# Transformer decoder layer with memory cross-attention and a routed mixture of experts

A Trainium2 kernel in Tile, and a series of changes to it. Each change is traced through the code, then its result is given.

The kernel runs one decoder layer over 512 tokens of width 1024: gated attention and a spatial branch, cross-attention to a memory, then 64 routed experts and one shared expert. Most matmuls work on float32r high and low parts through `mm3`, into eight PSUM banks shared by three tags. The expert loop has N = 65 blocks, the 64 experts and one overflow block; turn n multiplies block n up while block n-1 is multiplied down and scattered by an accumulating indirect DMA into one of two DRAM accumulators. `accs[0]` is seeded with `ALPHA` times the residual and `accs[1]` with the shared expert's output, while weights stream through the rotating slots of `Ring`. `X` takes `accs[1]` in the last turn and `accs[0]` after the loop, and is normalised into `out`; the accumulators are pool tiles like the SBUF buffers, so tracked dependencies become the semaphore waits between engines and queues.

## The inputs

The reference program's inputs, by name, type and shape:

~~~text
x: float32 [1, 512, 1024]
mem: float32 [1, 256, 1024]
ln_in_g: float32 [1024]
ln_in_b: float32 [1024]
w_in: float32 [1, 1024, 7168]
b_in: float32 [1, 7168]
ln_v_g: float32 [1, 1024]
ln_v_b: float32 [1, 1024]
w_spatial: float32 [1, 8, 128, 128]
b_spatial: float32 [1, 8, 128]
w_out: float32 [1, 1024, 1024]
ln1_g: float32 [1, 1024]
ln1_b: float32 [1, 1024]
w_mem_q: float32 [1, 1024, 512]
w_mem_kv: float32 [1, 1024, 1024]
w_mem_o: float32 [1, 512, 1024]
ln2_g: float32 [1, 1024]
ln2_b: float32 [1, 1024]
w_router: float32 [1, 1024, 64]
router_bias: float32 [1, 64]
w_exp_gate: float32 [1, 64, 1024, 256]
w_exp_up: float32 [1, 64, 1024, 256]
w_exp_down: float32 [1, 64, 256, 1024]
w_sh_gate: float32 [1, 1024, 256]
w_sh_up: float32 [1, 1024, 256]
w_sh_down: float32 [1, 256, 1024]
ln3_g: float32 [1, 1024]
ln3_b: float32 [1, 1024]
~~~

## The kernel

This version passes the check below.

~~~python
from contextlib import ExitStack
from itertools import chain
import concourse.bass as bass
import concourse.tile as tile
from concourse import mybir
from concourse.masks import make_identity
from concourse._compat import with_exitstack
FT = mybir.dt.float32
FR = mybir.dt.float32r
BF = mybir.dt.bfloat16
I32 = mybir.dt.int32
AF = mybir.ActivationFunctionType
OP = mybir.AluOpType
PSUM = bass.MemoryType.PSUM
DRAM = bass.MemoryType.DRAM
T = 512
D = 1024
KC = 8
NCH = 4
H = 8
MH = 4
ML = 256
NE = 64
EH = 256
ALPHA = 2.0 ** 0.25
EPS = 1e-5
SCALE = 128.0 ** -0.5
NEG = -1e30
RA, RP, RX = 3, 7, 10
XT = ("x01", "x23", "t01")
@with_exitstack
def decoder_layer(ctx: ExitStack, tc: tile.TileContext, I, out, dbg=None):
    nc = tc.nc
    dbg = dbg or {}
    cp = ctx.enter_context(tc.tile_pool(name="cp", bufs=1, reuse_waits="tile"))
    wq = ctx.enter_context(tc.tile_pool(name="wq", bufs=4, reuse_waits="tile"))
    pp = ctx.enter_context(tc.tile_pool(name="pp", bufs=1, space=PSUM))
    dp = ctx.enter_context(tc.tile_pool(name="dp", bufs=1, space=DRAM))
    sm = ctx.enter_context(tc.tile_pool(name="sm", bufs=4, reuse_waits="tile"))
    wr = ctx.enter_context(tc.tile_pool(name="wr", bufs=1, reuse_waits="tile"))
    ring = Ring(wr, 4)
    xx = ctx.enter_context(tc.tile_pool(name="xx", bufs=1, reuse_waits="tile"))
    xp_ctx = ctx.enter_context(ExitStack())
    xp = xp_ctx.enter_context(tc.tile_pool(name="xp", bufs=1, reuse_waits="tile"))
    x2d = dp.tile([T, D], FT, name="x2d")
    accs = [dp.tile([T, D], FT, name="acc%d" % i) for i in range(2)]
    x2dv = x2d.rearrange("(c t) d -> t c d", t=128)
    accv = [a.rearrange("(c t) d -> t c d", t=128) for a in accs]
    def row_pair(name, tag):
        t = xx.tile([128, 2, D], FT, name=name, tag=tag)
        return [t[:, i] for i in range(2)]
    def accps(i=None):
        return pp.tile([128, 512], FT, name="acc", tag="a", bufs=4)
    def trps():
        return pp.tile([128, 512], FT, name="trp", tag="b", bufs=2)
    def zps():
        return pp.tile([128, 512], FT, name="zp", tag="c", bufs=2)
    idf = cp.tile([128, 128], FT, name="idf")
    make_identity(nc, idf)
    mhalf = cp.tile([128, 1], FT, name="mhalf")
    nc.vector.memset(mhalf, -0.5)
    def bcast(src, n):
        return bass.AP(tensor=src.tensor, offset=src.offset, ap=[[0, 128], [1, n]])
    def split(hi, lo, src):
        return nc.scalar.copy(hi, src), nc.vector.tensor_sub(lo, src, hi.bitcast(FT))
    def mm3(ps, s, m, start, stop):
        nc.tensor.matmul(ps, s[0], m[0], start=start, stop=False)
        nc.tensor.matmul(ps, s[0], m[1], start=False, stop=False)
        nc.tensor.matmul(ps, s[1], m[0], start=False, stop=stop)
    def wpieces(view, K, N):
        per = min(K, 2048 // N)
        kk = max(1, 1024 // N)
        raw = []
        for k0 in range(0, K, per):
            raw.append(ring.tile([128, per, N]))
            nc.sync.dma_start(raw[-1], view[:, k0:k0 + per])
        for k0, r in zip(range(0, K, per), raw):
            for k1 in range(0, per, kk):
                hi = wq.tile([128, kk, N], FR, name="whi", tag="h")
                lo = wq.tile([128, kk, N], FR, name="wlo", tag="l")
                split(hi, lo, r[:, k1:k1 + kk])
                for j in range(kk):
                    yield k0 + k1 + j, (hi[:, j], lo[:, j])
    def resident(view, K, N):
        return [w for _, w in wpieces(view, K, N)]
    def ln_load(g, b):
        gt, bt = row_pair("ln", "t01")
        nc.sync.dma_start(gt, bcast(g, D))
        nc.sync.dma_start(bt, bcast(b, D))
        return gt, bt
    def centred(dst, src, g):
        st = sm.tile([128, 2, 6], FT, name="st", tag="st")
        for j in range(2):
            nc.vector.bn_stats(st[:, j], src[:, j * 512:(j + 1) * 512])
        mv = sm.tile([128, 2], FT, name="mv", tag="mv")
        nc.vector.bn_aggr(mv, st)
        rs = sm.tile([128, 1], FT, name="rs", tag="rs")
        nc.vector.tensor_scalar(rs, mv[:, 1:2], EPS, None, op0=OP.add)
        nc.gpsimd.tensor_tensor(rs, rs, mhalf, op=OP.pow)
        nc.vector.scalar_tensor_tensor(dst, src, mv[:, 0:1], g, op0=OP.subtract, op1=OP.mult)
        return rs
    def layer_norm(dst, src, gb):
        rs = centred(dst, src, gb[0])
        nc.vector.scalar_tensor_tensor(dst, dst, rs, gb[1], op0=OP.mult, op1=OP.add)
    xTh = xp.tile([128, KC, T], FR, name="xTh", tag="xTh")
    xTl = xp.tile([128, KC, T], FR, name="xTl", tag="xTl")
    X = row_pair("X01", "x01") + row_pair("X23", "x23")
    def residual(c, n0, ps, sums):
        sl = X[c][:, n0:n0 + 512]
        nc.vector.scalar_tensor_tensor(sl, sl, ALPHA, ps, op0=OP.mult, op1=OP.add,
                                       accum_out=sums[:, c, n0 // 512:n0 // 512 + 1])
    def norm_in(c, gb, junk):
        nm = sm.tile([128, 1], FT, name="nm", tag="nm")
        nc.scalar.activation(junk, X[c], AF.Identity, accum_out=nm)
        nc.vector.tensor_scalar(nm, nm, -1.0 / D, None, op0=OP.mult)
        return norm_tail(c, nm, gb, junk)
    def residual_norm(c, sums, gb, junk):
        nm = sm.tile([128, 1], FT, name="nm", tag="nm")
        nc.vector.tensor_scalar(nm, sums[:, c, 0:1], sums[:, c, 1:2], -1.0 / D, op0=OP.add, op1=OP.mult)
        return norm_tail(c, nm, gb, junk)
    def norm_tail(c, nm, gb, junk):
        sq = sm.tile([128, 1], FT, name="sq", tag="sq")
        nc.scalar.activation(junk, X[c], AF.Square, bias=nm, accum_out=sq)
        nc.vector.tensor_scalar(sq, sq, 1.0 / D, EPS, op0=OP.mult, op1=OP.add)
        nc.gpsimd.tensor_tensor(sq, sq, mhalf, op=OP.pow)
        nc.vector.scalar_tensor_tensor(X[c], X[c], nm, gb[0], op0=OP.add, op1=OP.mult)
        if gb[1] is None:
            return sq
        return nc.vector.scalar_tensor_tensor(X[c], X[c], sq, gb[1], op0=OP.mult, op1=OP.add)
    def xs(k, c):
        return xTh[:, k, c * 128:(c + 1) * 128], xTl[:, k, c * 128:(c + 1) * 128]
    def xm(k):
        return xTh[:, k], xTl[:, k]
    def transpose_split(hi, lo, src, c):
        sv = src.rearrange("t (p k) -> t k p", k=KC)
        for k0 in range(0, KC, 4):
            ps = trps().rearrange("p (k t) -> p k t", k=4)
            for k in range(4):
                nc.tensor.transpose(ps[:, k], sv[:, k0 + k], idf)
            sl = (slice(None), slice(k0, k0 + 4), slice(c * 128, (c + 1) * 128))
            last = split(hi[sl], lo[sl], ps)
        return last
    Kf = xx.tile([128, MH, ML], FT, name="Kf", tag="t2")
    Vf = xx.tile([128, 2, 512], FT, name="Vf", tag="t3")
    xv = I["x"][0].rearrange("(c t) d -> t c d", t=128)
    with tc.tile_pool(name="pk", bufs=1, reuse_waits="tile") as pk:
        mth = pk.tile([128, KC, ML], FR, name="mth")
        mtl = pk.tile([128, KC, ML], FR, name="mtl")
        mts = []
        w_kv = I["w_mem_kv"][0].rearrange("(p k) n -> p k n", k=KC)
        for c in range(2):
            mt = pk.tile([128, D], FT, name="mt", tag="mt", bufs=2)
            nc.sync.dma_start(mt, I["mem"][0, c * 128:(c + 1) * 128])
            mts.append(mt)
        for c in range(2):
            on_act, on_dve = transpose_split(mth, mtl, mts[c], c)
        wk = wpieces(w_kv[:, :, 0:512], KC, 512)
        with tc.issue_after(on_act.ins), tc.issue_after(on_dve.ins):
            w0 = next(wk)
        for c in range(NCH):
            nc.sync.dma_start(X[c], xv[:, c])
        gb = ln_load(I["ln_in_g"], I["ln_in_b"])
        junk = pk.tile([128, D], FT, name="junk")
        brow = pk.tile([56, 128], FT, name="brow")
        acc = [accps() for _ in range(MH)]
        for k, w in chain([w0], wk):
            if k == 4:
                nc.sync.dma_start(brow, I["b_in"][0].rearrange("(j p) -> j p", p=128))
            for j in range(MH):
                js = slice(j * 128, (j + 1) * 128)
                mm3(acc[j][:, 0:ML], (w[0][:, js], w[1][:, js]), (mth[:, k], mtl[:, k]), k == 0, k == KC - 1)
        for j in range(MH):
            nc.scalar.copy(Kf[:, j], acc[j][:, 0:ML])
        bps = zps()
        nc.tensor.transpose(bps[:, 0:56], brow, idf[0:56, 0:56])
        bcol = cp.tile([128, 56], FT, name="bcol")
        nc.vector.tensor_copy(bcol, bps[:, 0:56])
        for c in range(NCH):
            norm_in(c, gb, junk)
            transpose_split(xTh, xTl, X[c], c)
        acc = [accps() for _ in range(2)]
        for k, w in wpieces(w_kv[:, :, 512:1024], KC, 512):
            for c in range(2):
                cs = slice(c * 128, (c + 1) * 128)
                mm3(acc[c], (mth[:, k, cs], mtl[:, k, cs]), w, k == 0, k == KC - 1)
        for c in range(2):
            nc.scalar.copy(Vf[:, c], acc[c])
    w_in = I["w_in"][0].rearrange("(p k) n -> p k n", k=KC)
    def proj_tok(view, N, evac):
        acc = [accps() for _ in range(NCH)]
        for k, w in wpieces(view, KC, N):
            for c in range(NCH):
                mm3(acc[c][:, 0:N], xs(k, c), w, k == 0, k == KC - 1)
        for c in range(NCH):
            evac(c, acc[c][:, 0:N])
    def proj_feat(view, N, evac):
        nb = N // 128
        acc = [accps() for _ in range(nb)]
        for k, w in wpieces(view, KC, N):
            for j in range(nb):
                s = (w[0][:, j * 128:(j + 1) * 128], w[1][:, j * 128:(j + 1) * 128])
                mm3(acc[j], s, xm(k), k == 0, k == KC - 1)
        for j in range(nb):
            evac(j, acc[j])
    nmask = cp.tile([128, 128], FT, name="nmask")
    nc.vector.memset(nmask, 0.0)
    nc.gpsimd.affine_select(nmask, nmask, pattern=[[-1, 128]], base=0, channel_multiplier=1,
                            compare_op=OP.is_gt, fill=NEG)
    ones = cp.tile([128, 1], FT, name="ones")
    nc.vector.memset(ones, 1.0)
    yp_ctx = ctx.enter_context(ExitStack())
    yq = yp_ctx.enter_context(tc.tile_pool(name="yq", bufs=1, reuse_waits="tile"))
    Y = [yq.tile([128, T], FT, name="Y%d" % h, tag="y%d" % h) for h in range(H)]
    with tc.tile_pool(name="pb", bufs=1, reuse_waits="tile") as pb:
        ATh = pb.tile([128, NCH, T], FR, name="ATh")
        ATl = pb.tile([128, NCH, T], FR, name="ATl")
        nc.vector.memset(ATh[:, 3, 256:384].bitcast(FT), 0.0)
        nc.vector.memset(ATl[:, 3, 256:384].bitcast(FT), 0.0)
        def fm_split(tag, base, dst):
            def evac(j, ps):
                hi = pb.tile([128, T], FR, name=tag + "h", tag=tag + "h", bufs=2)
                lo = pb.tile([128, T], FR, name=tag + "l", tag=tag + "l", bufs=2)
                b = bcol[:, base + j:base + j + 1]
                nc.scalar.activation(hi, ps, AF.Identity, bias=b)
                nc.vector.scalar_tensor_tensor(lo, ps, b, hi.bitcast(FT), op0=OP.add, op1=OP.subtract)
                dst.append((hi, lo))
            return evac
        def attend(h, q, k, v):
            for i in range(NCH):
                n = 128 * (i + 1)
                nn = max(n, 256)
                tq = slice(i * 128, n)
                zp = zps()
                mm3(zp[:, 0:nn], (q[0][:, tq], q[1][:, tq]), (k[0][:, 0:nn], k[1][:, 0:nn]), True, True)
                nc.vector.tensor_tensor(zp[:, tq], zp[:, tq], nmask, op=OP.add)
                be = pb.tile([128, T], FT, name="be", tag="be", bufs=2)
                sy = pb.tile([128, T + 1], FT, name="sy", tag="sy", bufs=1)
                qq = pb.tile([128, T], FT, name="qq", tag="qq", bufs=1)
                nc.scalar.activation(be[:, 0:n], zp[:, 0:n], AF.Sigmoid, scale=SCALE)
                nc.scalar.activation(sy[:, 0:n], zp[:, 0:n], AF.Sigmoid, scale=-SCALE)
                nc.vector.memset(sy[:, n:n + 1], 1.0)
                nc.vector.tensor_tensor_scan(qq[:, 0:n][:, ::-1], sy[:, 1:n + 1][:, ::-1], ones.to_broadcast([128, n]),
                                             1.0, op0=OP.mult, op1=OP.mult)
                nc.vector.tensor_tensor(be[:, 0:n], be[:, 0:n], qq[:, 0:n], op=OP.mult)
                ps = trps().rearrange("p (j t) -> p j t", j=4)
                for j in range(i + 1):
                    nc.tensor.transpose(ps[:, j], be[:, j * 128:(j + 1) * 128], idf)
                split(ATh[:, 0:i + 1, tq], ATl[:, 0:i + 1, tq], ps[:, 0:i + 1])
            yp = zps()
            for j in range(NCH):
                t0 = min(128 * j, 256)
                mm3(yp[:, t0:T], (v[0][:, j], v[1][:, j]), (ATh[:, j, t0:T], ATl[:, j, t0:T]),
                    j == 0, j == NCH - 1)
            nc.vector.tensor_tensor(Y[h], Y[h], yp, op=OP.mult)
        for hp in range(H // 2):
            c0 = hp * 256
            qs, ks = [], []
            proj_feat(w_in[:, :, 2 * D + c0:2 * D + c0 + 256], 256, fm_split("q", 16 + 2 * hp, qs))
            proj_feat(w_in[:, :, 3 * D + c0:3 * D + c0 + 256], 256, fm_split("k", 24 + 2 * hp, ks))
            vh = pb.tile([128, NCH, 256], FR, name="vh", tag="vh")
            vl = pb.tile([128, NCH, 256], FR, name="vl", tag="vl")
            bvb = pb.tile([128, 256], FT, name="bvb", tag="bvb", bufs=2)
            nc.scalar.dma_start(bvb, bcast(I["b_in"][0, 4 * D + c0:4 * D + c0 + 256], 256))
            def v_evac(c, ps):
                nc.vector.tensor_tensor(ps, ps, bvb, op=OP.add)
                split(vh[:, c], vl[:, c], ps)
            proj_tok(w_in[:, :, 4 * D + c0:4 * D + c0 + 256], 256, v_evac)
            def gate_evac(j, ps):
                h = 2 * hp + j
                nc.scalar.activation(Y[h], ps, AF.Sigmoid, bias=bcol[:, 48 + h:49 + h])
            proj_feat(w_in[:, :, 6 * D + c0:6 * D + c0 + 256], 256, gate_evac)
            for j in range(2):
                dl = slice(j * 128, (j + 1) * 128)
                attend(2 * hp + j, qs[j], ks[j], (vh[:, :, dl], vl[:, :, dl]))
    up_ctx = ctx.enter_context(ExitStack())
    up = up_ctx.enter_context(tc.tile_pool(name="up", bufs=1, reuse_waits="tile"))
    U = [up.tile([128, T], FT, name="U%d" % h, tag="u%d" % h) for h in range(H)]
    with tc.tile_pool(name="pa", bufs=1, reuse_waits="tile") as pa:
        V = pa.tile([128, NCH, D], FT, name="V")
        bva = pa.tile([128, D], FT, name="bva")
        nc.scalar.dma_start(bva, bcast(I["b_in"][0, D:2 * D], D))
        bsp = pa.tile([128, H, 128], FT, name="bsp")
        nc.scalar.dma_start(bsp.rearrange("p g t -> p (g t)"), bcast(I["b_spatial"][0], D))
        wsp = pa.tile([128, H, 128], FT, name="wsp")
        nc.scalar.dma_start(wsp, I["w_spatial"][0].rearrange("g t s -> t g s"))
        gbv = ln_load(I["ln_v_g"], I["ln_v_b"])
        def v_block(n0):
            def evac(c, ps):
                sl = V[:, c, n0:n0 + 512]
                nc.vector.tensor_tensor(sl, ps, bva[:, n0:n0 + 512], op=OP.add)
                nc.scalar.activation(sl, sl, AF.Gelu)
            proj_tok(w_in[:, :, D + n0:D + n0 + 512], 512, evac)
        def u_block(n0):
            def evac(j, ps):
                h = n0 // 128 + j
                nc.scalar.activation(U[h], ps, AF.Gelu, bias=bcol[:, h:h + 1])
            proj_feat(w_in[:, :, n0:n0 + 512], 512, evac)
        v_block(0)
        v_block(512)
        wT = pa.tile([128, H, 128], FT, name="wT")
        for g in range(H):
            nc.gpsimd.affine_select(wsp[:, g], wsp[:, g], pattern=[[-1, 128]], base=0,
                                    channel_multiplier=1, compare_op=OP.is_ge, fill=0.0)
        for g0 in range(0, H, 4):
            ps = trps().rearrange("p (k t) -> p k t", k=4)
            for g in range(4):
                nc.tensor.transpose(ps[:, g], wsp[:, g0 + g], idf)
            nc.vector.tensor_copy(wT[:, g0:g0 + 4], ps)
        for c in range(NCH):
            layer_norm(V[:, c], V[:, c], gbv)
        u_block(0)
        u_block(512)
        for g in range(H):
            ps = zps().rearrange("p (c t) -> p c t", c=NCH)
            for c in range(NCH):
                nc.tensor.matmul(ps[:, c], V[:, c, g * 128:(g + 1) * 128], wT[:, g],
                                 start=True, stop=True)
            tm = pa.tile([128, NCH, 128], FT, name="tm", tag="tm", bufs=2)
            nc.vector.tensor_tensor(tm, ps, bsp[:, g][:, None, :].to_broadcast([128, NCH, 128]), op=OP.add)
            uv = U[g].rearrange("p (c t) -> p c t", c=NCH)
            nc.vector.tensor_tensor(uv, uv, tm, op=OP.mult)
    w2x = ctx.enter_context(tc.tile_pool(name="w2x", bufs=1, side="right", reuse_waits="tile"))
    kv_ctx = ctx.enter_context(ExitStack())
    kvp = kv_ctx.enter_context(tc.tile_pool(name="kvp", bufs=1, side="right", reuse_waits="tile"))
    KTh = kvp.tile([128, MH, ML], FR, name="KTh")
    KTl = kvp.tile([128, MH, ML], FR, name="KTl")
    Vl = kvp.tile([128, 2, 512], FR, name="Vl")
    with tc.tile_pool(name="pm", bufs=1, reuse_waits="tile") as pm:
        gb1 = ln_load(I["ln1_g"], I["ln1_b"])
        M = []
        def ga_block(n0):
            def evac(j, ps):
                h = n0 // 128 + j
                sg = pm.tile([128, T], FT, name="sg", tag="sg", bufs=2)
                nc.scalar.activation(sg, ps, AF.Sigmoid, bias=bcol[:, 40 + h:41 + h])
                nc.vector.tensor_tensor(sg, sg, U[h], op=OP.mult)
                nc.vector.tensor_tensor(sg, sg, Y[h], op=OP.add)
                M.append((up.tile([128, T], FR, name="Mh%d" % h, tag="u%d" % h),
                          yq.tile([128, T], FR, name="Ml%d" % h, tag="y%d" % h)))
                split(*M[h], sg)
                if "mT" in dbg:
                    nc.sync.dma_start(dbg["mT"][h * 128:(h + 1) * 128], sg)
            proj_feat(w_in[:, :, 5 * D + n0:5 * D + n0 + 512], 512, evac)
        ga_block(0)
        ga_block(512)
        split(KTh, KTl, Kf)
        Vh = xx.tile([128, 2, 512], FR, name="Vh", tag="t2")
        split(Vh, Vl, Vf)
        w_out = I["w_out"][0].rearrange("(k p) n -> p k n", p=128)
        sums = pm.tile([128, NCH, 2], FT, name="sums")
        junk = pm.tile([128, D], BF, name="junk")
        acc = [accps() for _ in range(NCH)]
        for k, w in wpieces(w_out[:, :, 0:512], KC, 512):
            for c in range(NCH):
                cs = slice(c * 128, (c + 1) * 128)
                mm3(acc[c], (M[k][0][:, cs], M[k][1][:, cs]), w, k == 0, k == KC - 1)
        for c in range(NCH):
            residual(c, 0, acc[c], sums)
        wo = resident(w_out[:, :, 512:1024], KC, 512)
        for c in range(NCH):
            cs = slice(c * 128, (c + 1) * 128)
            ps = accps()
            for k in range(KC):
                mm3(ps, (M[k][0][:, cs], M[k][1][:, cs]), wo[k], k == 0, k == KC - 1)
            residual(c, 512, ps, sums)
            residual_norm(c, sums, gb1, junk)
            transpose_split(xTh, xTl, X[c], c)
    up_ctx.close()
    yp_ctx.close()
    if "x1" in dbg:
        [nc.sync.dma_start(dbg["x1"][c * 128:(c + 1) * 128], X[c]) for c in range(NCH)]
    ring.add(w2x, 2)
    rp_ctx = ctx.enter_context(ExitStack())
    rt = rp_ctx.enter_context(tc.tile_pool(name="rt", bufs=1, reuse_waits="tile"))
    iota1 = cp.tile([128, 128], FT, name="iota1")
    for a in range(2):
        nc.gpsimd.iota(iota1[:, 64 * a:64 * a + 64].rearrange("p (x b y) -> p x b y", x=2, b=8),
                       pattern=[[64, 2], [1, 8], [16, 4]], base=1 + 8 * a, channel_multiplier=0,
                       allow_small_or_imprecise_dtypes=True)
    posm = cp.tile([128, NCH, NE], FT, name="posm")
    PL = 5
    pay = cp.tile([128, NCH, NE, PL], BF, name="pay")
    cnt = cp.tile([128, NE], FT, name="cnt")
    wroh = rt.tile([128, KC, NE], FR, name="wroh")
    wrol = rt.tile([128, KC, NE], FR, name="wrol")
    rb = rt.tile([128, NE], FT, name="rb")
    nc.scalar.dma_start(rb, bcast(I["router_bias"], NE))
    before = rt.tile([128, 128], BF, name="before")
    nc.vector.memset(before, 1.0)
    nc.gpsimd.affine_select(before, before, pattern=[[1, 128]], base=0, channel_multiplier=-1,
                            compare_op=OP.is_gt, fill=0.0)
    onesb = rt.tile([128, 128], BF, name="onesb")
    nc.vector.memset(onesb, 1.0)
    nc.gpsimd.iota(pay[:, :, :, 0], pattern=[[0, NCH], [0, NE]], base=0, channel_multiplier=1,
                   allow_small_or_imprecise_dtypes=True)
    nc.gpsimd.iota(pay[:, :, :, 1], pattern=[[128, NCH], [0, NE]], base=-1024, channel_multiplier=0,
                   allow_small_or_imprecise_dtypes=True)
    Mb = rt.tile([128, NCH, NE], BF, name="Mb")
    W = rt.tile([128, NCH, NE], FT, name="W")
    G12 = rt.tile([128, NCH, 12], FT, name="G12")
    nc.vector.memset(G12, NEG)
    g8 = rt.tile([128, NCH, 8], FT, name="g8")
    def route(c0):
        cc = slice(c0, c0 + 2)
        ts = slice(c0 * 128, c0 * 128 + 256)
        lT = zps()[0:NE, 0:256]
        for k in range(KC):
            mm3(lT, (wroh[:, k], wrol[:, k]), (xTh[:, k, ts], xTl[:, k, ts]), k == 0, k == KC - 1)
        lTs = rt.tile([NE, 256], FT, name="lTs")
        nc.scalar.copy(lTs, lT)
        lg = zps()[:, 0:2 * NE].rearrange("p (c e) -> p c e", c=2)
        for i in range(2):
            nc.tensor.transpose(lg[:, i], lTs[:, i * 128:(i + 1) * 128], idf[0:NE, 0:NE])
        sc = rt.tile([128, 2, NE], FT, name="sc")
        nc.scalar.activation(sc, lg, AF.Sigmoid)
        se = rt.tile([128, 2, NE], FT, name="se")
        nc.vector.tensor_tensor(se, sc, rb[:, None, :].to_broadcast([128, 2, NE]), op=OP.add)
        m8 = rt.tile([128, 2, 8, 8], FT, name="m8")
        for i in range(2):
            for g in range(8):
                nc.vector.max(m8[:, i, g], se[:, i, g * 8:(g + 1) * 8])
        nc.vector.tensor_tensor(G12[:, cc, 0:8], m8[:, :, :, 0], m8[:, :, :, 1], op=OP.add)
        for i in range(2):
            nc.vector.max(g8[:, c0 + i], G12[:, c0 + i, 0:8])
        nc.vector.memset(g8[:, cc, 4:8], NEG)
        gr = rt.tile([128, 2, 12], FT, name="gr")
        for i in range(2):
            nc.vector.match_replace(gr[:, i], g8[:, c0 + i], G12[:, c0 + i], -NEG)
        gk = rt.tile([128, 2, 8], FT, name="gk")
        nc.vector.tensor_scalar(gk, gr[:, :, 0:8], -NEG, NEG, op0=OP.is_lt, op1=OP.mult)
        sev = se.rearrange("p c (g e) -> p (c g) e", g=8)
        gkv = gk.rearrange("p c g -> p (c g)")
        nc.vector.tensor_tensor(sev, sev, gkv[:, :, None].to_broadcast([128, 16, 8]), op=OP.add)
        t8 = rt.tile([128, 2, 8], FT, name="t8")
        su = rt.tile([128, 2], FT, name="su2")
        for i in range(2):
            nc.vector.max(t8[:, i], se[:, i])
            nc.vector.match_replace(se[:, i], t8[:, i], se[:, i], -NEG)
        nc.vector.tensor_scalar(Mb[:, cc], se, -NEG, None, op0=OP.is_ge)
        for i in range(2):
            nc.vector.scalar_tensor_tensor(W[:, c0 + i], se[:, i], -NEG, sc[:, i], op0=OP.is_ge, op1=OP.mult,
                                           accum_out=su[:, i:i + 1])
        nc.vector.reciprocal(su, su)
        nc.vector.scalar_tensor_tensor(W[:, cc], W[:, cc], 2.5, su[:, :, None].to_broadcast([128, 2, NE]),
                                       op0=OP.mult, op1=OP.mult)
        nc.vector.tensor_copy(pay[:, cc, :, 2], W[:, cc])
        nc.vector.tensor_tensor(W[:, cc], W[:, cc], pay[:, cc, :, 2], op=OP.subtract)
        nc.vector.tensor_copy(pay[:, cc, :, 3], W[:, cc])
        nc.vector.tensor_tensor(pay[:, cc, :, 4], W[:, cc], pay[:, cc, :, 3], op=OP.subtract)
    with tc.tile_pool(name="pc", bufs=1, reuse_waits="tile") as pc:
        gb2 = ln_load(I["ln2_g"], I["ln2_b"])
        wro = pc.tile([128, KC, NE], FT, name="wro")
        nc.scalar.dma_start(wro, I["w_router"][0].rearrange("(p k) n -> p k n", k=KC))
        split(wroh, wrol, wro)
        sums = pc.tile([128, NCH, 2], FT, name="sums")
        junk = pc.tile([128, D], BF, name="junk")
        QTh = pc.tile([128, MH, T], FR, name="QTh")
        QTl = pc.tile([128, MH, T], FR, name="QTl")
        wqm = resident(I["w_mem_q"][0].rearrange("(p k) n -> p k n", k=KC), KC, 512)
        def mem_q(hf, j):
            hs = slice(hf * 256, (hf + 1) * 256)
            js = slice(j * 128, (j + 1) * 128)
            ps = accps()[:, 0:256]
            for k in range(KC):
                mm3(ps, (wqm[k][0][:, js], wqm[k][1][:, js]), (xTh[:, k, hs], xTl[:, k, hs]),
                    k == 0, k == KC - 1)
            nc.scalar.activation(QTh[:, j, hs], ps, AF.Copy, scale=-SCALE)
            nc.vector.scalar_tensor_tensor(QTl[:, j, hs], ps, -SCALE, QTh[:, j, hs].bitcast(FT),
                                           op0=OP.mult, op1=OP.subtract)
        def softmax(hf, h):
            exs = []
            for c in range(2):
                cs = slice(hf * 256 + c * 128, hf * 256 + (c + 1) * 128)
                zp = zps()
                mm3(zp[:, 0:ML], (QTh[:, h, cs], QTl[:, h, cs]), (KTh[:, h], KTl[:, h]), True, True)
                mx = sm.tile([128, 1], FT, name="mx", tag="mx")
                nc.vector.tensor_reduce(out=mx, in_=zp[:, 0:ML], op=OP.min, axis=mybir.AxisListType.X)
                ex = pc.tile([128, ML], FT, name="ex", tag="ex", bufs=3)
                su = sm.tile([128, 1], FT, name="su", tag="su")
                nc.scalar.activation(ex, zp[:, 0:ML], AF.Exp, scale=-1.0, bias=mx, accum_out=su)
                nc.vector.reciprocal(su, su)
                nc.vector.tensor_scalar(ex, ex, su, None, op0=OP.mult)
                exs.append(ex)
            return exs
        def weights_T(exs):
            PTh = pc.tile([128, 2, 256], FR, name="PTh", tag="PTh", bufs=2)
            PTl = pc.tile([128, 2, 256], FR, name="PTl", tag="PTl", bufs=2)
            ps = trps().rearrange("p (j t) -> p j t", j=2)
            for c in range(2):
                for j in range(2):
                    nc.tensor.transpose(ps[:, j, c * 128:(c + 1) * 128], exs[c][:, j * 128:(j + 1) * 128], idf)
            split(PTh, PTl, ps)
            return PTh, PTl
        def values(hf, h, P):
            hs = slice(hf * 256, (hf + 1) * 256)
            op = accps()[:, 0:256]
            ds_ = slice(h * 128, (h + 1) * 128)
            for j in range(2):
                mm3(op, (Vh[:, j, ds_], Vl[:, j, ds_]), (P[0][:, j], P[1][:, j]), j == 0, j == 1)
            split(QTh[:, h, hs], QTl[:, h, hs], op)
        def mem_o(c, n0):
            cs = slice(c * 128, (c + 1) * 128)
            ps = accps()
            for k in range(MH):
                w = (wo[k][0][:, n0:n0 + 512], wo[k][1][:, n0:n0 + 512])
                mm3(ps, (QTh[:, k, cs], QTl[:, k, cs]), w, k == 0, k == MH - 1)
            residual(c, n0, ps, sums)
        def norm(c):
            last = residual_norm(c, sums, gb2, junk)
            nc.scalar.dma_start(x2dv[:, c], X[c])
            return last
        def finish(c):
            transpose_split(xTh, xTl, X[c], c)
            ax = pc.tile([128, D], FT, name="ax", tag="ax", bufs=1)
            nc.scalar.activation(ax, X[c], AF.Copy, scale=ALPHA)
            nc.scalar.dma_start(accv[0][:, c], ax)
        for j in range(MH - 1):
            mem_q(0, j)
        fill = [lambda j=j: mem_q(1, j) for j in range(MH)]
        wo = []
        def load_wo():
            wo.extend(resident(I["w_mem_o"][0].rearrange("(k p) n -> p k n", p=128), MH, D))
        fill2 = [lambda: mem_o(0, 0), lambda: (mem_o(0, 512), norm(0)),
                 lambda: mem_o(1, 0), lambda: (mem_o(1, 512), norm(1))]
        fill += fill2
        heads = [(hf, h) for hf in range(2) for h in range(MH)]
        z = softmax(*heads[0])
        mem_q(0, MH - 1)
        for i, (hf, h) in enumerate(heads):
            P = weights_T(z)
            if i + 1 < len(heads):
                z = softmax(*heads[i + 1])
            fill[i]()
            values(hf, h, P)
            if i == MH - 1:
                load_wo()
        finish(0)
        mem_o(2, 0)
        mem_o(2, 512)
        norm(2)
        finish(1)
        mem_o(3, 0)
        mem_o(3, 512)
        last = norm(3)
        with tc.issue_after(last.ins):
            route(0)
        finish(2)
        finish(3)
        route(2)
    if "x2" in dbg:
        [nc.sync.dma_start(dbg["x2"][c * 128:(c + 1) * 128], X[c]) for c in range(NCH)]
    if "W" in dbg:
        nc.sync.dma_start(dbg["W"].rearrange("(c t) e -> t c e", t=128), W)
    pps = zps()
    for c in range(NCH):
        o = pps[:, c * NE:(c + 1) * NE]
        nc.tensor.matmul(o, before, Mb[:, c], start=True, stop=c == 0)
        for cc in range(c):
            nc.tensor.matmul(o, onesb, Mb[:, cc], start=False, stop=cc == c - 1)
    nc.vector.scalar_tensor_tensor(posm, pps[:, 0:NCH * NE].rearrange("p (c e) -> p c e", c=NCH), 1.0, Mb,
                                   op0=OP.add, op1=OP.mult)
    cps = zps()
    for c in range(NCH):
        nc.tensor.matmul(cps[:, 0:NE], onesb, Mb[:, c], start=c == 0, stop=c == NCH - 1)
    nc.vector.tensor_copy(cnt, cps[:, 0:NE])
    def shared():
        with tc.tile_pool(name="sh", bufs=1, reuse_waits="tile") as sh:
            HTh = sh.tile([128, 2, T], FR, name="HTh")
            HTl = sh.tile([128, 2, T], FR, name="HTl")
            wsg = resident(I["w_sh_gate"][0].rearrange("(p k) n -> p k n", k=KC), KC, EH)
            wsu = resident(I["w_sh_up"][0].rearrange("(p k) n -> p k n", k=KC), KC, EH)
            for hf in range(2):
                hs = slice(hf * 256, (hf + 1) * 256)
                for j in range(2):
                    js = slice(j * 128, (j + 1) * 128)
                    pg, pu = accps()[:, 0:256], accps()[:, 0:256]
                    for w, ps in ((wsg, pg), (wsu, pu)):
                        for k in range(KC):
                            mm3(ps, (w[k][0][:, js], w[k][1][:, js]), (xTh[:, k, hs], xTl[:, k, hs]),
                                k == 0, k == KC - 1)
                    SG = sh.tile([128, 256], FT, name="SG", tag="SG", bufs=2)
                    nc.scalar.activation(SG, pg, AF.Silu)
                    nc.vector.tensor_tensor(SG, SG, pu, op=OP.mult)
                    split(HTh[:, j, hs], HTl[:, j, hs], SG)
            stage = xp.tile([128, NCH, D], FT, name="stage", tag="xTh")
            wsd = ring.tile([128, 2, D])
            nc.sync.dma_start(wsd, I["w_sh_down"][0].rearrange("(k p) n -> p k n", p=128))
            for n0 in (0, 512):
                hi = wq.tile([128, 2, 512], FR, name="shi", tag="h")
                lo = wq.tile([128, 2, 512], FR, name="slo", tag="l")
                split(hi, lo, wsd[:, :, n0:n0 + 512])
                for c in range(NCH):
                    cs = slice(c * 128, (c + 1) * 128)
                    ps = accps()
                    for k in range(2):
                        mm3(ps, (HTh[:, k, cs], HTl[:, k, cs]), (hi[:, k], lo[:, k]), k == 0, k == 1)
                    nc.scalar.copy(stage[:, c, n0:n0 + 512], ps)
                    if n0:
                        nc.scalar.dma_start(accv[1][:, c], stage[:, c])
    kv_ctx.close()
    w2a = ctx.enter_context(tc.tile_pool(name="w2a", bufs=1, side="right", reuse_waits="tile"))
    ea = ctx.enter_context(tc.tile_pool(name="ea", bufs=2, side="right", reuse_waits="tile"))
    late = []
    mark = [None]
    xgs = []
    for i in range(4):
        t = ea.tile([128, D], FT, name="xg%d" % i, tag="xg%d" % i, bufs=1)
        nc.gpsimd.memset(t, 0.0)
        xgs.append(t)
    def gather(idx):
        xg = xgs.pop(0)
        nc.gpsimd.indirect_dma_start(out=xg, out_offset=None, in_=x2d,
                                     in_offset=bass.IndirectOffsetOnAxis(ap=idx, axis=0),
                                     bounds_check=T - 1, oob_is_err=False)
        return xg
    def load_gu(gate_v, up_v):
        halves = []
        for k0 in (0, 4):
            t = ring.tile([128, 2, 4, EH])
            for j, v in enumerate((gate_v, up_v)):
                nc.sync.dma_start(t[:, j], v[:, k0:k0 + 4])
            halves.append(t)
        return halves
    def load_d(down_v):
        t = ring.tile([128, 2, D])
        nc.sync.dma_start(t, down_v)
        return t
    def block_x(xg, slot):
        xb = late[1][:, slot]
        transpose_split(xb[:, :, 0], xb[:, :, 1], xg, 0)
        xgs.append(xg)
    def block_up(wgu, slot, half, hp):
        x = late[1][:, slot]
        for k0 in range(4 * half, 4 * half + 4, 2):
            hi = wq.tile([128, 2, 2, EH], FR, name="ehi", tag="h")
            lo = wq.tile([128, 2, 2, EH], FR, name="elo", tag="l")
            split(hi, lo, wgu[half][:, :, k0 - 4 * half:k0 - 4 * half + 2].rearrange("p g k n -> p k g n"))
            for j in range(2):
                k = k0 + j
                m = (hi[:, j].rearrange("p g n -> p (g n)"), lo[:, j].rearrange("p g n -> p (g n)"))
                mm3(hp, (x[:, k, 0], x[:, k, 1]), m, k == 0, k == KC - 1)
    def block_h(hp, gate):
        hh = late[0].tile([128, EH], FT, name="hh", tag="hh")
        nc.scalar.activation(hh, hp[:, 0:EH], AF.Silu)
        mark[0] = nc.vector.scalar_tensor_tensor(hh, hp[:, EH:2 * EH], gate, hh, op0=OP.mult, op1=OP.mult)
        hv = hh.rearrange("t (p k) -> t k p", k=2)
        hps = zps().rearrange("p (k t) -> p k t", k=4)
        for k in range(2):
            nc.tensor.transpose(hps[:, k], hv[:, k], idf)
        hth = late[0].tile([128, 2, 128], FR, name="hth", tag="hth")
        htl = late[0].tile([128, 2, 128], FR, name="htl", tag="htl")
        split(hth, htl, hps[:, 0:2])
        return hth, htl
    def down_split(wd):
        w = []
        for k in range(2):
            hi = wq.tile([128, D], FR, name="dhi", tag="h")
            lo = wq.tile([128, D], FR, name="dlo", tag="l")
            split(hi, lo, wd[:, k])
            w.append((hi, lo))
        return w
    def block_down(w, h, idx, acc):
        yps = [accps(), accps()]
        for k in range(2):
            for j in range(2):
                js = slice(j * 512, (j + 1) * 512)
                mm3(yps[j], (h[0][:, k], h[1][:, k]), (w[k][0][:, js], w[k][1][:, js]), k == 0, k == 1)
        ys = late[0].tile([128, D], FT, name="ys", tag="ys")
        nc.scalar.copy(ys[:, 0:512], yps[0])
        nc.scalar.copy(ys[:, 512:1024], yps[1])
        nc.gpsimd.indirect_dma_start(out=accs[acc], out_offset=bass.IndirectOffsetOnAxis(ap=idx, axis=0),
                                     in_=ys, in_offset=None, bounds_check=T - 1, oob_is_err=False,
                                     compute_op=OP.add)
    EB = 8
    idxs = ea.tile([128, NE + 1], I32, name="idxs", bufs=1)
    gates = ea.tile([128, NE + 1], FT, name="gates", bufs=1)
    def finish_lists(lps, e0, n):
        sl = slice(e0, e0 + n)
        gl = ea.tile([128, 2, EB], FT, name="gl", tag="gl")
        nc.vector.tensor_copy(gl[:, :, 0:n], lps[:, :, 0:4:2].rearrange("p e j -> p j e"))
        nc.vector.scalar_tensor_tensor(idxs[:, sl], lps[:, :, 1], 1024.0, gl[:, 0, 0:n], op0=OP.add, op1=OP.add)
        nc.vector.tensor_tensor(gl[:, 1, 0:n], gl[:, 1, 0:n], lps[:, :, 3], op=OP.add)
        mark[0] = nc.vector.tensor_tensor(gates[:, sl], gl[:, 1, 0:n], lps[:, :, 4], op=OP.add)
    def entry(e):
        i = column[e]
        return idxs[:, i:i + 1], gates[:, i:i + 1]
    def onehots(oh, e):
        nc.vector.tensor_tensor(oh, iota1[:, None, :].to_broadcast([128, NCH, 128]),
                                posm[:, :, e:e + 1].to_broadcast([128, NCH, 128]), op=OP.is_equal)
    def list_mm(lps, oh, e):
        for c in range(NCH):
            nc.tensor.matmul(lps, oh[:, c], pay[:, c, e], start=c == 0, stop=c == NCH - 1)
    def lists(es):
        n = len(es)
        lps = zps()[:, 0:n * PL].rearrange("p (e j) -> p e j", e=n)
        for i, e in enumerate(es):
            oh = ea.tile([128, NCH, 128], BF, name="oh", tag="oh", bufs=3)
            onehots(oh, e)
            list_mm(lps[:, i], oh, e)
        finish_lists(lps, column[es[0]], n)
    queue = list(range(NE))
    column = {e: i for i, e in enumerate(queue + [None])}
    plain = list(queue)
    queue.insert(NE - 8, None)
    fetch = list(queue)
    wg_v = I["w_exp_gate"][0].rearrange("e (p k) n -> p e k n", k=KC)
    wu_v = I["w_exp_up"][0].rearrange("e (p k) n -> p e k n", k=KC)
    wd_v = I["w_exp_down"][0].rearrange("e (p k) n -> p e k n", k=2)
    oend = cp.tile([128, NE], FT, name="oend")
    obeg = cp.tile([128, NE], FT, name="obeg")
    jj = cp.tile([128, 1], FT, name="jj")
    novi = cp.tile([1, 1], I32, name="novi")
    def overflow_tables():
        nc.vector.tensor_scalar(obeg, cnt, 128.0, None, op0=OP.is_gt)
        for lim in (256.0, 384.0):
            nc.vector.scalar_tensor_tensor(obeg, cnt, lim, obeg, op0=OP.is_gt, op1=OP.add)
        nc.vector.tensor_tensor_scan(oend, obeg, ones.to_broadcast([128, NE]), 0.0, op0=OP.add, op1=OP.mult)
        nc.vector.tensor_tensor(obeg, oend, obeg, op=OP.subtract)
        nc.vector.memset(jj, 0.0)
        nc.vector.tensor_scalar(novi, oend[0:1, NE - 1:NE], 1.0, None, op0=OP.max)
    def overflow_list(op_):
        t1 = op_.tile([128, NE], FT, name="t1")
        eid = op_.tile([128, 1], FT, name="eid")
        nc.vector.scalar_tensor_tensor(t1, oend, jj, ones.to_broadcast([128, NE]), op0=OP.is_le, op1=OP.mult,
                                       accum_out=eid)
        eii = op_.tile([1, 1], I32, name="eii")
        nc.vector.tensor_scalar(eii, eid[0:1], float(NE - 1), None, op0=OP.min)
        es = bass.ds(nc.vector.value_load(eii[0:1, 0:1], min_val=0, max_val=NE - 1), 1)
        base = op_.tile([128, 1], FT, name="base")
        nc.vector.tensor_scalar(base, obeg[:, es], jj, -128.0, op0=OP.subtract, op1=OP.mult)
        iob = op_.tile([128, 128], FT, name="iob")
        nc.vector.tensor_scalar(iob, iota1, base, 128.0, op0=OP.add, op1=OP.add)
        oh = op_.tile([128, NCH, 128], BF, name="oh2")
        nc.vector.tensor_tensor(oh, iob[:, None, :].to_broadcast([128, NCH, 128]),
                                posm[:, :, es].to_broadcast([128, NCH, 128]), op=OP.is_equal)
        pb20 = op_.tile([128, NCH, PL], BF, name="pb20")
        nc.vector.tensor_copy(pb20, pay[:, :, es].rearrange("p c e j -> p c (e j)"))
        nc.vector.tensor_scalar(jj, jj, 1.0, None, op0=OP.add)
        return eii, oh, pb20
    def overflow_entry(oh, pb20):
        lps = zps()[:, 0:PL].rearrange("p (e j) -> p e j", e=1)
        for c in range(NCH):
            nc.tensor.matmul(lps[:, 0], oh[:, c], pb20[:, c], start=c == 0, stop=c == NCH - 1)
        finish_lists(lps, column[None], 1)
    def views(e):
        return [v[:, e] for v in (wg_v, wu_v, wd_v)]
    def overflow_views(eii):
        er = nc.sync.value_load(eii[0:1, 0:1], min_val=0, max_val=NE - 1)
        return [v[:, bass.ds(er, 1)].rearrange("p e k n -> p (e k) n") for v in (wg_v, wu_v, wd_v)]
    AHEAD = 4
    gx = {}
    lists(plain[0:AHEAD])
    for e in plain[0:AHEAD]:
        gx[e] = gather(entry(e)[0])
    lists(plain[AHEAD:EB])
    overflow_tables()
    shared()
    ring.add(w2a, 2, RA)
    ring.add(xx, tags=XT, at=RX)
    rp_ctx.close()
    xp_ctx.close()
    w2b_ctx = ctx.enter_context(ExitStack())
    w2b = w2b_ctx.enter_context(tc.tile_pool(name="w2b", bufs=1, reuse_waits="tile"))
    ring.add(w2b, 2, RP)
    ep = w2b_ctx.enter_context(tc.tile_pool(name="ep", bufs=2, reuse_waits="tile"))
    late += [ep, ep.tile([128, 2, KC, 2, 128], FR, name="xb", bufs=1)]
    opl = w2b_ctx.enter_context(tc.tile_pool(name="opl", bufs=1, reuse_waits="tile"))
    N = len(queue)
    done = [AHEAD, EB]
    def fetch_next():
        i, n = done
        if i == len(fetch):
            return
        e = fetch[i]
        if i + 1 < len(fetch) and fetch[i + 1] is None:
            with tc.issue_after(mark[0].ins):
                ovx.extend(overflow_list(opl))
        if e is None:
            overflow_entry(*ovx[1:])
        gx[e] = gather(entry(e)[0])
        done[0] += 1
        if n < len(plain) and len([f for f in fetch[i + 1:i + 3] if f in plain[n:]]):
            lists(plain[n:n + EB])
            done[1] += EB
    def block_views(n):
        return overflow_views(ovx[0]) if queue[n] is None else views(queue[n])
    def prepare_x(n):
        block_x(gx.pop(queue[n]), n % 2)
        fetch_next()
    def target(n):
        return (n + 1) % 2 if n < N - 2 else 0
    ovx = []
    vs = block_views(0)
    gu = load_gu(*vs[0:2])
    prepare_x(0)
    prev = None
    for n in range(N):
        if n == N - 6:
            ring.drop(XT)
        idx, gt = entry(queue[n])
        hp = accps()
        block_up(gu, n % 2, 0, hp)
        if prev:
            h = block_h(prev[1], prev[3])
        block_up(gu, n % 2, 1, hp)
        down_v = vs[2]
        if n + 1 < N:
            vs = block_views(n + 1)
            gu = load_gu(*vs[0:2])
        if prev:
            wd = down_split(prev[0])
        if n + 1 < N:
            prepare_x(n + 1)
        if prev:
            block_down(wd, h, prev[2], target(n - 1))
        prev = (load_d(down_v), hp, idx, gt)
        if n == N - 1:
            X[:] = row_pair("y01", "x01") + row_pair("y23", "x23")
            for c in range(NCH):
                nc.sync.dma_start(X[c], accv[1][:, c])
            fg, fb = row_pair("fin", "t01")
            junk = xx.tile([128, D], FT, name="junk", tag="t2")
            nc.scalar.dma_start(fg, bcast(I["ln3_g"], D))
            nc.scalar.dma_start(fb, bcast(I["ln3_b"], D))
    block_down(down_split(prev[0]), block_h(prev[1], prev[3]), prev[2], 0)
    nov = nc.values_load(novi[0:1, 0:1], min_val=1, max_val=32)
    with tc.For_i(1, nov, 1):
        eii, *ov = overflow_list(opl)
        overflow_entry(*ov)
        idx, gt = entry(None)
        xg = gather(idx)
        vs = overflow_views(eii)
        gu, wd = load_gu(*vs[0:2]), load_d(vs[2])
        block_x(xg, 0)
        hp = accps()
        block_up(gu, 0, 0, hp)
        block_up(gu, 0, 1, hp)
        block_down(down_split(wd), block_h(hp, gt), idx, 0)
    ov_ = out[0].rearrange("(c t) d -> t c d", t=128)
    for c in range(NCH):
        nc.gpsimd.dma_start(X[c], accv[0][:, c], accum_op=OP.add)
    for c in range(NCH):
        if c in (0, 2):
            rs = centred(X[c], X[c], fg)
        else:
            rs = norm_in(c, (fg, None), junk)
        parts = 2 if c == NCH - 1 else 1
        w = D // parts
        for i in range(parts):
            sl = slice(i * w, (i + 1) * w)
            nc.vector.scalar_tensor_tensor(X[c][:, sl], X[c][:, sl], rs, fb[:, sl], op0=OP.mult, op1=OP.add)
            nc.scalar.dma_start(ov_[:, c, sl], X[c][:, sl])
class Ring:
    def __init__(self, pool, n):
        self.slots, self.n = [], 0
        self.add(pool, n)
    def add(self, pool, n=0, at=0, tags=()):
        self.slots[at:at] = [(pool, t) for t in tags] or [(pool, "w%d" % (self.n + i)) for i in range(n)]
        self.n += n
    def drop(self, tags):
        self.slots = [s for s in self.slots if s[1] not in tags]
    def tile(self, shape):
        pool, tag = self.slots.pop(0)
        self.slots.append((pool, tag))
        return pool.tile(shape, FT, name="wraw", tag=tag, bufs=1)
_INS = ["x", "mem", "ln_in_g", "ln_in_b", "w_in", "b_in", "ln_v_g", "ln_v_b", "w_spatial", "b_spatial",
        "w_out", "ln1_g", "ln1_b", "w_mem_q", "w_mem_kv", "w_mem_o", "ln2_g", "ln2_b",
        "w_router", "router_bias", "w_exp_gate", "w_exp_up", "w_exp_down",
        "w_sh_gate", "w_sh_up", "w_sh_down", "ln3_g", "ln3_b"]
def kernel(**inputs):
    import numpy as np
    import concourse.bacc as bacc
    from concourse.bass_utils import run_bass_kernel_spmd
    nc = bacc.Bacc("TRN2", target_bir_lowering=False, num_devices=1)
    arrays, aps = {}, {}
    for name in _INS:
        a = np.ascontiguousarray(inputs[name])
        arrays["in_%s_dram" % name] = a
        aps[name] = nc.dram_tensor("in_%s_dram" % name, a.shape, mybir.dt.from_np(a.dtype),
                                   kind="ExternalInput").ap()
    out = nc.dram_tensor("out_0_dram", (1, T, D), FT, kind="ExternalOutput").ap()
    with tile.TileContext(nc) as tc:
        decoder_layer(tc, aps, out)
    r = run_bass_kernel_spmd(nc, [arrays], core_ids=[0])
    return r.results[0]["out_0_dram"]
~~~

## The check

Each version is built for the chip and then run in the instruction-level simulator with its race detector on. The run must end, and the outputs must be finite and agree with the reference within bounds. A version can fail by a data race (a PSUM bank conflict among them), a semaphore race, a deadlock, NaN or inf, wrong values, a read of memory that it has not written, or a refusal by the build. The simulator fills memory that was never written with NaN and refuses most reads of bytes that still belong to an earlier tile. Tile gives a tile its slot at its first write; tiles of one tag take their slots in the order in which the code first writes them, while other ready work may be reordered; a deadlock over slots is found when the kernel is built.

## Change 1, to the kernel above

~~~diff
--- before.py
+++ after.py
@@ -817,7 +817,7 @@
         if n == N - 1:
             X[:] = row_pair("y01", "x01") + row_pair("y23", "x23")
             for c in range(NCH):
-                nc.sync.dma_start(X[c], accv[1][:, c])
+                nc.sync.dma_start(X[c], accv[n % 2][:, c])
             fg, fb = row_pair("fin", "t01")
             junk = xx.tile([128, D], FT, name="junk", tag="t2")
             nc.scalar.dma_start(fg, bcast(I["ln3_g"], D))
~~~

In the last turn of the expert loop, the load that fills X takes its accumulator from accv[n % 2] instead of accv[1]. Two things are to be checked: whether that load and the closing accumulate from accv[0] together bring each of the two accumulators into X exactly once, and whether every block_down scatter into the accumulator loaded there is issued before the load.

`queue` has 64 experts and one `None`, so N is 65 and the load runs in turn n = 64, where `accv[n % 2]` is `accv[0]`. `finish` seeds `accs[0]` with `ALPHA` times the residual, and `shared` stores its output through `accv[1][:, c]`. By `return (n + 1) % 2 if n < N - 2 else 0`, the 32 even blocks 0 to 62 go to `accs[1]`; the odd blocks 1 to 63 and block 64 go to `accs[0]`. The closing `nc.gpsimd.dma_start(X[c], accv[0][:, c], accum_op=OP.add)` reads `accs[0]` again. X thus receives `accs[0]` twice and `accs[1]` not at all.

Block 63 is scattered earlier in turn 64, ahead of the load. Block 64 and the overflow blocks of the `For_i` loop are scattered to accumulator 0 after it, so only the closing accumulate carries them, once.

The seed and the 32 odd blocks are therefore counted twice, while the shared expert and 32 even blocks are missing. The final normalisation works on that sum, and `out` holds wrong values.

Verdict: it gives wrong values.

Result: the version gave wrong values.

~~~text
output 0 (1, 512, 1024): relative error 3.292e-01 (under 2e-2 is asked for); farthest at (0, 477, 129): 4.263874053955078 for -0.994347333908081
~~~

## Change 2, to the kernel above

~~~diff
--- before.py
+++ after.py
@@ -105,9 +105,9 @@
     xTh = xp.tile([128, KC, T], FR, name="xTh", tag="xTh")
     xTl = xp.tile([128, KC, T], FR, name="xTl", tag="xTl")
     X = row_pair("X01", "x01") + row_pair("X23", "x23")
-    def residual(c, n0, ps, sums):
+    def residual(c, n0, ps, sums, scale=ALPHA):
         sl = X[c][:, n0:n0 + 512]
-        nc.vector.scalar_tensor_tensor(sl, sl, ALPHA, ps, op0=OP.mult, op1=OP.add,
+        nc.vector.scalar_tensor_tensor(sl, sl, scale, ps, op0=OP.mult, op1=OP.add,
                                        accum_out=sums[:, c, n0 // 512:n0 // 512 + 1])
     def norm_in(c, gb, junk):
         nm = sm.tile([128, 1], FT, name="nm", tag="nm")
@@ -659,12 +659,41 @@
             split(hi, lo, wd[:, k])
             w.append((hi, lo))
         return w
-    def block_down(w, h, idx, acc):
+    def down(w, h):
         yps = [accps(), accps()]
         for k in range(2):
             for j in range(2):
                 js = slice(j * 512, (j + 1) * 512)
                 mm3(yps[j], (h[0][:, k], h[1][:, k]), (w[k][0][:, js], w[k][1][:, js]), k == 0, k == 1)
+        return yps
+    def block_keep(yps, idx):
+        tok = sm.tile([128, 1], FT, name="tok", tag="nm")
+        nc.vector.tensor_copy(tok, idx)
+        if not ohs:
+            o = ring.tile([128, 4, T], FR)
+            ohs.extend(o[:, i] for i in range(4))
+        oh = ohs.pop(0)
+        y = ring.tile([128, 2, D], FR)
+        hi, lo = y[:, 0], y[:, 1]
+        nc.vector.tensor_scalar(oh, iotaT, tok, None, op0=OP.is_equal)
+        for j in range(2):
+            js = slice(j * 512, (j + 1) * 512)
+            split(hi[:, js], lo[:, js], yps[j])
+        return oh, hi, lo
+    def kept_rows(kept, c, n0, more=None):
+        ps = accps()
+        last = 2 * len(kept) - 1
+        i = 0
+        if more:
+            nc.tensor.matmul(ps, idf, more[c][:, n0:n0 + 512], start=True, stop=False)
+            i, last = 1, last + 1
+        for oh, hi, lo in kept:
+            for y in (hi, lo):
+                nc.tensor.matmul(ps, oh[:, c * 128:(c + 1) * 128], y[:, n0:n0 + 512], start=i == 0, stop=i == last)
+                i += 1
+        return ps
+    def block_down(w, h, idx, acc):
+        yps = down(w, h)
         ys = late[0].tile([128, D], FT, name="ys", tag="ys")
         nc.scalar.copy(ys[:, 0:512], yps[0])
         nc.scalar.copy(ys[:, 512:1024], yps[1])
@@ -787,8 +816,9 @@
     def prepare_x(n):
         block_x(gx.pop(queue[n]), n % 2)
         fetch_next()
-    def target(n):
-        return (n + 1) % 2 if n < N - 2 else 0
+    kept, ohs = [], []
+    iotaT = xx.tile([128, T], FT, name="iotaT", tag="t3")
+    nc.gpsimd.iota(iotaT, pattern=[[1, T]], base=0, channel_multiplier=0, allow_small_or_imprecise_dtypes=True)
     ovx = []
     vs = block_views(0)
     gu = load_gu(*vs[0:2])
@@ -811,18 +841,26 @@
             wd = down_split(prev[0])
         if n + 1 < N:
             prepare_x(n + 1)
-        if prev:
-            block_down(wd, h, prev[2], target(n - 1))
+        if n == N - 1:
+            kept.append(block_keep(down(wd, h), prev[2]))
+        elif prev:
+            block_down(wd, h, prev[2], n % 2)
         prev = (load_d(down_v), hp, idx, gt)
         if n == N - 1:
             X[:] = row_pair("y01", "x01") + row_pair("y23", "x23")
             for c in range(NCH):
-                nc.sync.dma_start(X[c], accv[1][:, c])
+                nc.sync.dma_start(X[c], accv[n % 2][:, c])
             fg, fb = row_pair("fin", "t01")
             junk = xx.tile([128, D], FT, name="junk", tag="t2")
             nc.scalar.dma_start(fg, bcast(I["ln3_g"], D))
             nc.scalar.dma_start(fb, bcast(I["ln3_b"], D))
-    block_down(down_split(prev[0]), block_h(prev[1], prev[3]), prev[2], 0)
+            X1 = []
+            for c0 in (0, 2):
+                t = ring.tile([128, 2, D])
+                X1 += [t[:, 0], t[:, 1]]
+            for c in range(NCH):
+                nc.sync.dma_start(X1[c], accv[(n - 1) % 2][:, c])
+    kept.append(block_keep(down(down_split(prev[0]), block_h(prev[1], prev[3])), prev[2]))
     nov = nc.values_load(novi[0:1, 0:1], min_val=1, max_val=32)
     with tc.For_i(1, nov, 1):
         eii, *ov = overflow_list(opl)
@@ -859,10 +897,10 @@
         self.n += n
     def drop(self, tags):
         self.slots = [s for s in self.slots if s[1] not in tags]
-    def tile(self, shape):
+    def tile(self, shape, dtype=FT):
         pool, tag = self.slots.pop(0)
         self.slots.append((pool, tag))
-        return pool.tile(shape, FT, name="wraw", tag=tag, bufs=1)
+        return pool.tile(shape, dtype, name="wraw", tag=tag, bufs=1)
 _INS = ["x", "mem", "ln_in_g", "ln_in_b", "w_in", "b_in", "ln_v_g", "ln_v_b", "w_spatial", "b_spatial",
         "w_out", "ln1_g", "ln1_b", "w_mem_q", "w_mem_kv", "w_mem_o", "ln2_g", "ln2_b",
         "w_router", "router_bias", "w_exp_gate", "w_exp_up", "w_exp_down",
~~~

The last two expert blocks go through block_keep into ring tiles instead of being scattered, accumulators alternate by n % 2, and X and X1 are loaded from them. Two things are to be checked: whether the results held in kept and X1 reach out, and whether X after the accumulate from accv[0] contains accs[0] and accs[1] once each.

`kept` receives block 63 in turn n = 64 and block 64 after the loop, as a one-hot tile with `hi` and `lo` parts. `X1` is loaded from `accv[(n - 1) % 2]`, which is `accv[1]`. The tail that produces `out` consists of the accumulate into `X[c]`, `centred` or `norm_in` with `fg` and `junk`, the scaling with `rs` and `fb`, and the store of `X[c][:, sl]`. Its operands include neither `kept` nor `X1`, so both stop in their ring tiles.

`block_down(wd, h, prev[2], n % 2)` runs in turns 1 to 63. It sends the 32 even blocks 0 to 62 to `accs[1]` and the 31 odd blocks 1 to 61 to `accs[0]`. In turn 64 `accv[n % 2]` is `accv[0]`, and the closing accumulate adds `accv[0]` once more.

X thus counts the `ALPHA` seed and 31 blocks twice. It lacks all of `accs[1]`, which holds the shared expert and 32 blocks, and it lacks blocks 63 and 64. The normalised output is wrong.

Verdict: it gives wrong values.

Result: the version gave wrong values.

~~~text
output 0 (1, 512, 1024): relative error 3.324e-01 (under 2e-2 is asked for); farthest at (0, 477, 129): 4.263874053955078 for -0.994347333908081
~~~

## Change 3, to the kernel above

~~~diff
--- before.py
+++ after.py
@@ -105,9 +105,9 @@
     xTh = xp.tile([128, KC, T], FR, name="xTh", tag="xTh")
     xTl = xp.tile([128, KC, T], FR, name="xTl", tag="xTl")
     X = row_pair("X01", "x01") + row_pair("X23", "x23")
-    def residual(c, n0, ps, sums):
+    def residual(c, n0, ps, sums, scale=ALPHA):
         sl = X[c][:, n0:n0 + 512]
-        nc.vector.scalar_tensor_tensor(sl, sl, ALPHA, ps, op0=OP.mult, op1=OP.add,
+        nc.vector.scalar_tensor_tensor(sl, sl, scale, ps, op0=OP.mult, op1=OP.add,
                                        accum_out=sums[:, c, n0 // 512:n0 // 512 + 1])
     def norm_in(c, gb, junk):
         nm = sm.tile([128, 1], FT, name="nm", tag="nm")
@@ -659,12 +659,41 @@
             split(hi, lo, wd[:, k])
             w.append((hi, lo))
         return w
-    def block_down(w, h, idx, acc):
+    def down(w, h):
         yps = [accps(), accps()]
         for k in range(2):
             for j in range(2):
                 js = slice(j * 512, (j + 1) * 512)
                 mm3(yps[j], (h[0][:, k], h[1][:, k]), (w[k][0][:, js], w[k][1][:, js]), k == 0, k == 1)
+        return yps
+    def block_keep(yps, idx):
+        tok = sm.tile([128, 1], FT, name="tok", tag="nm")
+        nc.vector.tensor_copy(tok, idx)
+        if not ohs:
+            o = ring.tile([128, 4, T], FR)
+            ohs.extend(o[:, i] for i in range(4))
+        oh = ohs.pop(0)
+        y = ring.tile([128, 2, D], FR)
+        hi, lo = y[:, 0], y[:, 1]
+        nc.vector.tensor_scalar(oh, iotaT, tok, None, op0=OP.is_equal)
+        for j in range(2):
+            js = slice(j * 512, (j + 1) * 512)
+            split(hi[:, js], lo[:, js], yps[j])
+        return oh, hi, lo
+    def kept_rows(kept, c, n0, more=None):
+        ps = accps()
+        last = 2 * len(kept) - 1
+        i = 0
+        if more:
+            nc.tensor.matmul(ps, idf, more[c][:, n0:n0 + 512], start=True, stop=False)
+            i, last = 1, last + 1
+        for oh, hi, lo in kept:
+            for y in (hi, lo):
+                nc.tensor.matmul(ps, oh[:, c * 128:(c + 1) * 128], y[:, n0:n0 + 512], start=i == 0, stop=i == last)
+                i += 1
+        return ps
+    def block_down(w, h, idx, acc):
+        yps = down(w, h)
         ys = late[0].tile([128, D], FT, name="ys", tag="ys")
         nc.scalar.copy(ys[:, 0:512], yps[0])
         nc.scalar.copy(ys[:, 512:1024], yps[1])
@@ -787,8 +816,9 @@
     def prepare_x(n):
         block_x(gx.pop(queue[n]), n % 2)
         fetch_next()
-    def target(n):
-        return (n + 1) % 2 if n < N - 2 else 0
+    kept, ohs = [], []
+    iotaT = xx.tile([128, T], FT, name="iotaT", tag="t3")
+    nc.gpsimd.iota(iotaT, pattern=[[1, T]], base=0, channel_multiplier=0, allow_small_or_imprecise_dtypes=True)
     ovx = []
     vs = block_views(0)
     gu = load_gu(*vs[0:2])
@@ -811,18 +841,26 @@
             wd = down_split(prev[0])
         if n + 1 < N:
             prepare_x(n + 1)
-        if prev:
-            block_down(wd, h, prev[2], target(n - 1))
+        if n == N - 1:
+            kept.append(block_keep(down(wd, h), prev[2]))
+        elif prev:
+            block_down(wd, h, prev[2], n % 2)
         prev = (load_d(down_v), hp, idx, gt)
         if n == N - 1:
             X[:] = row_pair("y01", "x01") + row_pair("y23", "x23")
             for c in range(NCH):
-                nc.sync.dma_start(X[c], accv[1][:, c])
+                nc.sync.dma_start(X[c], accv[n % 2][:, c])
             fg, fb = row_pair("fin", "t01")
             junk = xx.tile([128, D], FT, name="junk", tag="t2")
             nc.scalar.dma_start(fg, bcast(I["ln3_g"], D))
             nc.scalar.dma_start(fb, bcast(I["ln3_b"], D))
-    block_down(down_split(prev[0]), block_h(prev[1], prev[3]), prev[2], 0)
+            X1 = []
+            for c0 in (0, 2):
+                t = ring.tile([128, 2, D])
+                X1 += [t[:, 0], t[:, 1]]
+            for c in range(NCH):
+                nc.sync.dma_start(X1[c], accv[(n - 1) % 2][:, c])
+    kept.append(block_keep(down(down_split(prev[0]), block_h(prev[1], prev[3])), prev[2]))
     nov = nc.values_load(novi[0:1, 0:1], min_val=1, max_val=32)
     with tc.For_i(1, nov, 1):
         eii, *ov = overflow_list(opl)
@@ -835,15 +873,17 @@
         hp = accps()
         block_up(gu, 0, 0, hp)
         block_up(gu, 0, 1, hp)
-        block_down(down_split(wd), block_h(hp, gt), idx, 0)
+        more = [block_keep(down(down_split(wd), block_h(hp, gt)), idx)]
+        for c in range(NCH):
+            for n0 in (0, 512):
+                sl = X[c][:, n0:n0 + 512]
+                nc.vector.tensor_tensor(sl, sl, kept_rows(more, c, n0), op=OP.add)
     ov_ = out[0].rearrange("(c t) d -> t c d", t=128)
+    sums = opl.tile([128, NCH, 2], FT, name="fsums")
     for c in range(NCH):
-        nc.gpsimd.dma_start(X[c], accv[0][:, c], accum_op=OP.add)
-    for c in range(NCH):
-        if c in (0, 2):
-            rs = centred(X[c], X[c], fg)
-        else:
-            rs = norm_in(c, (fg, None), junk)
+        for n0 in (0, 512):
+            residual(c, n0, kept_rows(kept, c, n0, X1), sums, 1.0)
+        rs = residual_norm(c, sums, (fg, None), junk)
         parts = 2 if c == NCH - 1 else 1
         w = D // parts
         for i in range(parts):
@@ -859,10 +899,10 @@
         self.n += n
     def drop(self, tags):
         self.slots = [s for s in self.slots if s[1] not in tags]
-    def tile(self, shape):
+    def tile(self, shape, dtype=FT):
         pool, tag = self.slots.pop(0)
         self.slots.append((pool, tag))
-        return pool.tile(shape, FT, name="wraw", tag=tag, bufs=1)
+        return pool.tile(shape, dtype, name="wraw", tag=tag, bufs=1)
 _INS = ["x", "mem", "ln_in_g", "ln_in_b", "w_in", "b_in", "ln_v_g", "ln_v_b", "w_spatial", "b_spatial",
         "w_out", "ln1_g", "ln1_b", "w_mem_q", "w_mem_kv", "w_mem_o", "ln2_g", "ln2_b",
         "w_router", "router_bias", "w_exp_gate", "w_exp_up", "w_exp_down",
~~~

The last two blocks and the overflow blocks of the `For_i` loop stay on chip and are added to X by one-hot matmuls, with X1 carrying the second accumulator into the final normalisation. Two things are to be checked: whether the ring tiles behind kept, ohs and X1 keep their slots until kept_rows last reads them, and whether X and X1 load different accumulators after each one's last scatter.

The ring has 13 slots in the loop: four from `wr`, two each from `w2x`, `w2a` and `w2b`, and three from `XT`. `ring.drop(XT)` at n = 59 leaves 10. From turn 64 on the calls are `o`, block 63's `y`, `load_d`, two for `X1`, block 64's `y`, then in the overflow loop two for `load_gu`, `load_d` and a `y`. Those are ten calls on ten slots taken in rotation, so none displaces another before `kept_rows` reads it. Blocks 63, 64 and the overflow take separate quarters of `o`.

In turn 64 `accv[n % 2]` is `accv[0]` and `accv[(n - 1) % 2]` is `accv[1]`. `block_down` runs in turns 1 to 63, so the last scatters are issued in turns 62 and 63. Both accumulators are pool tiles, and the tracked dependency supplies the completion wait that the Trainium skill's DMA page asks for.

In the tail `kept_rows` starts its bank once, with the matmul that brings in `X1`, and adds both blocks in four more. Empty list rows have index 1024 and match nothing in `iotaT`. Every term enters X once.

Verdict: it passes the check.

Result: the version passed the check.

## Change 4, on top of change 3

~~~diff
--- before.py
+++ after.py
@@ -849,7 +849,7 @@
         if n == N - 1:
             X[:] = row_pair("y01", "x01") + row_pair("y23", "x23")
             for c in range(NCH):
-                nc.sync.dma_start(X[c], accv[n % 2][:, c])
+                nc.sync.dma_start(X[c], accv[1][:, c])
             fg, fb = row_pair("fin", "t01")
             junk = xx.tile([128, D], FT, name="junk", tag="t2")
             nc.scalar.dma_start(fg, bcast(I["ln3_g"], D))
~~~

The load that fills X in the last turn of the expert loop names accv[1] instead of accv[n % 2], while X1 is still loaded from accv[(n - 1) % 2]. Two things are to be checked: whether X and X1 together hold accs[0] and accs[1] once each, and whether the last block_down scatter into each accumulator loaded is issued before its load.

In turn n = 64 the line `nc.sync.dma_start(X[c], accv[1][:, c])` fills X from `accs[1]`. Further down in the same turn, `nc.sync.dma_start(X1[c], accv[(n - 1) % 2][:, c])` has (64 - 1) % 2 = 1, so `X1` is also filled from `accs[1]`. The tail adds `X1` to X through `kept_rows(kept, c, n0, X1)` and `residual` with scale 1.0. X then holds `accs[1]` twice and `accs[0]` not at all.

`block_down(wd, h, prev[2], n % 2)` runs in turns 1 to 63, and its last scatter into `accs[1]` is block 62 in turn 63. Both loads come in turn 64, and the dependency on the pool tile makes them wait for it, so each reads a complete accumulator.

What is lost is `accs[0]`: the `ALPHA`-scaled residual that `finish` stored there and the 31 odd blocks 1 to 61. The shared expert and the 32 even blocks are counted twice. The final normalisation therefore runs on rows without the residual stream, and `out` is wrong.

Verdict: it gives wrong values.

Result: the version gave wrong values.

~~~text
output 0 (1, 512, 1024): relative error 1.161e+00 (under 2e-2 is asked for); farthest at (0, 119, 128): 7.194408416748047 for -7.991262435913086
~~~
